# A change to a kernel

A Trainium2 kernel in raw Bass. Each change is traced through the code before it is run; then its result is given, and at the end why.

## The inputs

From the reference program:

~~~python
D_MODEL = 1024
BATCH = 1
SEQ = 512
DEPTH = 2
MLA_HEADS = 8
MLA_NOPE = 64
MLA_ROPE = 32
MLA_V = 64
MLA_Q_RANK = 768
MLA_KV_RANK = 256
DSA_HEADS = 4
DSA_DIM = 64
IDX_HEADS = 8
IDX_DIM = 32
DSA_TOPK_MAX = 256
RET_HEADS = 4
RET_DK = 64
RET_DV = 64
RET_CHUNK = 128
D_FF = 4 * D_MODEL
ROPE_THETA = 10000.0
EPS = 1e-6
Q_BLOCK = 128
MIX_WIDTH = MLA_HEADS * MLA_V + DSA_HEADS * DSA_DIM + RET_HEADS * RET_DV
MLA_COLS = (MLA_Q_RANK, MLA_KV_RANK, MLA_ROPE)
DSA_COLS = (DSA_HEADS * DSA_DIM, DSA_DIM, DSA_DIM, IDX_HEADS * IDX_DIM, IDX_DIM, IDX_HEADS)
RET_COLS = (RET_HEADS * RET_DK, RET_HEADS * RET_DK, RET_HEADS * RET_DV, RET_HEADS * RET_DV)
SPLITS = MLA_COLS + DSA_COLS + RET_COLS
IN_WIDTH = sum(SPLITS)
HEAD_DIM = 64
N_GDN = 6
N_NSA = 6
N_NSA_KV = 2
NSA_REP = N_NSA // N_NSA_KV
N_SB = 4
D_GDN = N_GDN * HEAD_DIM
D_NSA = N_NSA * HEAD_DIM
D_NSA_KV = N_NSA_KV * HEAD_DIM
D_SB = N_SB * HEAD_DIM
D_MIX = D_GDN + D_NSA + D_SB
GDN_CONV = 4
GDN_CHUNK = 64
def setup_inputs(seed=0):
    out = dict(first_inputs(seed))
    for name, value in second_inputs(seed + 1).items():
        if name != "x":
            out[name + "_2"] = value
    return out
def setup_inputs(seed=0):
    import zlib
    import numpy as np
    out = dict(_drawn_inputs(seed))
    spreads = {}
    factors = {'g_q': 6.91,
     'ln_mix_2': 4.99,
     'gdn_norm_2': 25.567,
     'nsa_pe_k_2': 8.0,
     'nsa_norm_2': 64.0,
     'sb_norm_2': 64.0,
     'ln_ffn_2': 7.472,
     'ln_ple_2': 64.0,
     'ple_norm_2': 185.747,
     'ln_final_2': 169.628,
     'nsa_pe_v_2': 8.0}
    for name, (base, spread) in spreads.items():
        noise = np.random.default_rng([zlib.crc32(name.encode()), seed]).standard_normal(out[name].shape)
        drawn = base * np.exp(spread * noise) if base else spread * noise
        out[name] = jnp.asarray(drawn.astype(out[name].dtype))
    for name, factor in factors.items():
        out[name] = (out[name] * factor).astype(out[name].dtype)
    return out
~~~

## The kernel

This version passes the check below. Parts that the changes do not touch are left out, as marked.

~~~python
import math
from contextlib import ExitStack, contextmanager
import numpy as np
import concourse.bass as bass
from concourse import mybir
from concourse.alu_op_type import AluOpType as ALU
F32 = mybir.dt.float32
F32R = mybir.dt.float32r
I32 = mybir.dt.int32
ACT = mybir.ActivationFunctionType
AX = mybir.AxisListType
P = 128
SEQ = 512
TT = SEQ // P
DM = 1024
# ... lines 16 to 19 left out
BANK = 512
# ... lines 21 to 43 left out
GDN_H, NSA_H, NSA_G, SB_H = 6, 6, 2, 4
# ... lines 45 to 69 left out
def chunks_of(rows, cols, width=512, deep=4, row0=0, col0=0):
# ... lines 71 to 81 left out
B_WEIGHTS = [
# ... lines 83 to 87 left out
    ("w_up", chunks_of(DM, B_HALF)), ("w_up", chunks_of(DM, B_HALF, col0=D_FF2)),
    ("w_down", chunks_of(B_HALF, DM)),
    ("w_up", chunks_of(DM, B_HALF, col0=B_HALF)), ("w_up", chunks_of(DM, B_HALF, col0=D_FF2 + B_HALF)),
    ("w_down", chunks_of(B_HALF, DM, row0=B_HALF // P)),
    ("w_ple", chunks_of(D_PLE, DM)), ("w_ple_gate", chunks_of(DM, DM)),
# ... lines 93 to 96 left out
def tensor(nc, name, shape, dt, **where):
    NAMES[name] = NAMES.get(name, 0) + 1
    return nc.sbuf_tensor(name if NAMES[name] == 1 else f"{name}_{NAMES[name]}", shape, dt, **where)
class Steps:
    def __init__(self, engine, sem):
        self.engine, self.sem, self.count = engine, sem, 0
    def __call__(self, instruction):
# ... lines 104 to 109 stand in the diff
        self.n_stage = 0
# ... lines 111 to 117 stand in the diff
    def sb(self, name, shape, dt=F32):
        return self.ctx.enter_context(tensor(self.nc, name, shape, dt))
    @contextmanager
    def stage(self, name, *signals):
# ... lines 122 to 129 stand in the diff
            nc.release_semaphore(s)
        self.old = sems
# ... lines 132 to 134 left out
        for _ in range(n):
            self.nc.tensor.transpose(self.ps[:, bank, 0:P], self.ident, self.ident)
    def plan_loads(self, drams):
        self.queue, self.offsets, self.slots = [], [], []
        for prefix, weights, slot0 in (("a_", A_WEIGHTS, 0), ("b_", B_WEIGHTS, 1)):
            base = len(self.queue) - slot0
            for l in range(DEPTH):
                at = {}
                for name, chunks in weights:
                    for k, kt, n, w in chunks:
                        self.slots.append((len(self.queue) - base) % RING)
# ... lines 146 to 151 left out
    def in_slot(self, i):
        return [j for j in range(i + 1) if self.slots[j] == self.slots[i]]
    def load_up_to(self, sp, end, first=0, slot_read=None):
        for i in range(self.loaded, min(end, self.end)):
            before = self.in_slot(i)[:-1]
            if slot_read is not None and before and before[-1] >= first:
                slot_read(sp, before[-1])
# ... lines 159 to 161 left out
            sp.dma_start(self.ring[:, self.slots[i], 0:kt * w], src).then_inc(self.slot_full[self.slots[i]], 16)
        self.loaded = max(self.loaded, min(end, self.end))
    def chunk(self, i):
        _, (_, kt, _, w), _ = self.queue[i]
# ... lines 166 to 171 stand in the diff
            self.nc.sync.sem_clear(s)
    def layers(self, n):
        for l in range(n):
            with ExitStack() as ctx:
                yield l, ctx
def x_root(c, pool, half, i, meaned, count):
    nc = c.nc
    nc.gpsimd.tensor_scalar(c.x_rstd[:, i], c.x_ssq[:], 1.0 / DM, EPS, ALU.mult, ALU.add).then_inc(meaned, 1)
    pool.wait_ge(meaned, count)
    return nc.gpsimd.tensor_tensor(c.x_rstd[:, i], c.x_rstd[:, i], half[:, 0:TT], ALU.pow)
class SplitWeights:
    def __init__(self, core, ctx, name, n_chunks, hi_made, lo_made, gain=None):
        self.c, self.hi_made, self.lo_made, self.gain = core, hi_made, lo_made, gain or {}
        self.first, self.n = core.used, n_chunks
        self.plan = [q[1] for q in core.queue[self.first:self.first + n_chunks]]
        self.tiles = [0]
        for k, kt, n, w in self.plan:
            self.tiles.append(self.tiles[-1] + kt)
        self.buf = ctx.enter_context(tensor(core.nc, name + "whl", [P, 2, 2, CHUNK], F32R, side="right"))
        core.used += n_chunks
# ... lines 192 to 200 left out
        src, g, row = self.c.chunk(self.first + j), self.gain.get(j), self.plan[j][0]
# ... lines 202 to 210 left out
        src, g, row = self.c.chunk(self.first + j), self.gain.get(j), self.plan[j][0]
# ... lines 212 to 220 left out
    def slot_read(self, sp, i):
        sp.wait_ge(self.lo_made, self.tiles[i - self.first + 1])
    def load(self, sp):
        self.c.load_up_to(sp, self.first + self.n + RING, self.first, self.slot_read)
# ... lines 225 to 231 left out
def norm_transpose(c, name, src, groups, gain, half, hl, load=None):
    nc = c.nc
    G = len(groups)
    with ExitStack() as ctx:
        sb = lambda n, s: ctx.enter_context(tensor(nc, name + n, s, F32))
        xn, junk = sb("xn", [P, TT, DM]), sb("junk", [P, DM])
        ssq, rstd = sb("ssq", [P, TT, G]), sb("rstd", [P, TT, G])
        with c.stage(name, "squares", "mean", "rstd", "rows", "turned", "kept", "arrived") as (
                block, squares, mean, rstd_ready, rows, turned, kept, arrived):
            if load is not None:
                @block.sync
                def _(sp):
                    sp.dma_start(*load).then_inc(arrived, 16)
                    sp.wait_ge(arrived, 16)
            @block.scalar
            def _(act):
                n = 0
                for t in range(TT):
                    for g, (a, w) in enumerate(groups):
                        if n:
                            act.wait_ge(squares, n)
                        nc.scalar.activation(junk[:, a:a + w], src[:, t, a:a + w], ACT.Square,
                                             accum_out=ssq[:, t, g:g + 1]).then_inc(squares, 1)
                        n += 1
                for k in range(8):
                    act.wait_ge(turned, k + 1)
                    nc.scalar.activation(hl[:, 0, k, :], c.banks(k), ACT.Copy,
                                         scale=gain[:, k:k + 1]).then_inc(kept, 1)
            @block.gpsimd
            def _(pool):
                for t in range(TT):
                    pool.wait_ge(squares, G * (t + 1))
                    for g, (a, w) in enumerate(groups):
                        nc.gpsimd.tensor_scalar(ssq[:, t, g:g + 1], ssq[:, t, g:g + 1], 1.0 / w, EPS,
                                                ALU.mult, ALU.add).then_inc(mean, 1)
                    pool.wait_ge(mean, G * (t + 1))
                    nc.gpsimd.tensor_tensor(rstd[:, t, :], ssq[:, t, :], half[:, 0:G],
                                            ALU.pow).then_inc(rstd_ready, 1)
# ... lines 270 to 282 left out
            def _(pe):
                for t in range(TT):
                    pe.wait_ge(rows, G * (t + 1))
                    for k in range(8):
                        ins = nc.tensor.transpose(c.ps[:, k, t * P:(t + 1) * P],
                                                  xn[:, t, k * P:(k + 1) * P], c.ident)
                        if t == TT - 1:
                            ins.then_inc(turned, 1)
# ... lines 291 to 307 left out
        def _(sp):
            w.load(sp)
# ... lines 310 to 350 left out
        def _(act):
            made = 0
            for n, parts in enumerate(cols):
                while made < min(parts[-1] + 2, at):
                    w.make_hi(act, made)
                    made += 1
                keep(act, n, True)
        @block.vector
        def _(dve):
            made = 0
            for n, parts in enumerate(cols):
                while made < min(parts[-1] + 2, at):
                    w.make_lo(dve, made)
                    made += 1
                keep(dve, n, False)
class SplitKeys:
    def __init__(self, hi, lo):
        self.hi, self.lo = hi, lo
class QuerySplit:
    def __init__(self, nc, qT, qhl, n):
        self.nc, self.qT, self.qhl, self.n = nc, qT, qhl, n
# ... lines 372 to 375 left out
        r, to = slice(HD * (f % 2), HD * (f % 2 + 1)), slice(HD * (1 - f % 2), HD * (2 - f % 2))
# ... lines 377 to 393 left out
            def _(pool):
                also_pool(pool, made)
# ... lines 396 to 453 left out
        def _(pe):
            for k in range(n):
                for t in range(TT):
                    ins = nc.tensor.transpose(c.ps[:, k, t * P:(t + 1) * P], src(t, k), c.ident)
                ins.then_inc(turned, 1)
        @block.scalar
        def _(act):
            for k in range(n):
                act.wait_ge(turned, k + 1)
                nc.scalar.copy(hl[:, 0, k, :], c.banks(k)).then_inc(his, 1)
        @block.vector
        def _(dve):
            for k in range(n):
                dve.wait_ge(his, k + 1)
                nc.vector.tensor_tensor(hl[:, 1, k, :], c.banks(k), hl[:, 0, k, :].bitcast(F32), ALU.subtract)
# ... lines 469 to 478 left out
            def _(sp):
                w.load(sp)
# ... lines 481 to 543 left out
class TokenSplit:
    def __init__(self, c, hl, src, turned, his, los):
        self.c, self.hl, self.src = c, hl, src
        self.turned, self.his, self.los = turned, his, los
# ... lines 548 to 571 left out
class ResidualNorm:
    def __init__(self, c, w, parts, aT, k0, x, split, sems, free, ready, scaled=None):
        self.c, self.w, self.parts, self.aT, self.k0, self.x, self.split = c, w, parts, aT, k0, x, split
        self.filled, self.added, self.squares, self.meaned, self.rooted, self.rows = sems
        self.free, self.ready = free, ready
        self.k_tiles = sum(w.plan[j][1] for j in parts[0])
        self.ssq, self.rstd, self.junk, self.xn, self.half = scaled or (None,) * 5
    def piece(self, pe, n, j, t):
        w, c = self.w, self.c
        row, kt, _, width = w.plan[j]
# ... lines 582 to 606 left out
        _, _, n0, width = self.w.plan[self.parts[n][0]]
# ... lines 608 to 610 left out
    def square(self, act, n, t):
        act.wait_ge(self.added, n * TT + t + 1)
        if n or t:
            act.wait_ge(self.squares, n * TT + t)
        self.c.nc.scalar.activation(self.junk, self.x[:, t, n * BANK:(n + 1) * BANK], ACT.Square,
                                    accum_out=self.ssq[:, t, n:n + 1]).then_inc(self.squares, 1)
    def mean(self, dve, t):
        dve.wait_ge(self.squares, TT + t + 1)
# ... lines 619 to 625 left out
    def scale(self, dve, t):
# ... lines 627 to 629 left out
        self.c.nc.vector.tensor_scalar(self.xn[:, t % 2, :], self.x[:, t, :], self.rstd[:, t, :],
                                     DM ** 0.5, ALU.mult, ALU.mult).then_inc(self.rows, 1)
# ... lines 632 to 688 left out
    def tensor(self, pe):
        for n, parts in enumerate(self.parts):
            for j in parts:
                for t in range(TT):
                    self.piece(pe, n, j, t)
# ... lines 694 to 704 left out
class Projection:
    def __init__(self, c, w, cols, aT, out, sems, free, ready, rstd=None, bank=None, act_tiles=(0, 2)):
        self.c, self.w, self.cols, self.aT, self.out, self.rstd = c, w, cols, aT, out, rstd
        self.bank = bank or (lambda n, t: (n % 2) * TT + t)
        self.filled, self.act_kept, self.dve_kept = sems
        self.free, self.ready = free, ready
        self.act_tiles = act_tiles
        self.dve_tiles = tuple(t for t in range(TT) if t not in act_tiles)
    def piece(self, pe, n, j, t):
        w, c = self.w, self.c
        row, kt, _, width = w.plan[j]
# ... lines 716 to 767 left out
    sb = sin.unsqueeze(2).broadcast_to(shape)
# ... lines 769 to 781 left out
    def __init__(self, c, rows, qiT, kiT, rel, tmp, score, best, cos, sin, sems):
        self.c, self.rows, self.qiT, self.kiT, self.rel, self.tmp = c, rows, qiT, kiT, rel, tmp
        self.score, self.best, self.cos, self.sin = score, best, cos, sin
        self.roped, self.turned, self.act_kept, self.dve_kept, self.dots, self.rectified, self.summed, self.step = sems
        self.units = [(t, h) for t in range(1, TT) for h in range(IDX_H)]
        self.steps = 0
# ... lines 788 to 851 left out
        for _ in range(n):
# ... lines 853 to 877 left out
def projections_a(c, hl, gains, half, proj, q, kcat, cos32, sin32, scratch, score, best, small_loads):
# ... lines 879 to 884 left out
    junk, tmp = flat[:, 0:DM], flat[:, DM:2 * DM]
# ... lines 886 to 889 left out
    with ExitStack() as ctx:
        sb = lambda n, s: ctx.enter_context(tensor(nc, "ain_" + n, s, F32))
        ssq, rstd = sb("ssq", [P, 3 * TT]), sb("rstd", [P, 3 * TT])
        with c.stage("ain", "hi", "lo", "x_turned", "x_his", "x_los", "squares", "meaned", "rooted", "in_filled",
# ... lines 894 to 966 left out
            def _(sp):
                small_loads(sp, arrived)
                w.load(sp)
                sp.wait_ge(arrived, 32)
# ... lines 971 to 997 left out
            def _(act):
# ... lines 999 to 1009 left out
                for n in range(n_in):
# ... lines 1011 to 1019 left out
                    if n == 3:
                        act.wait_ge(in_dve, 3)
                        for t in range(TT):
                            for g, (a, width) in enumerate(((A_CQ, Q_RANK), (A_CKV, KV_RANK))):
                                act.wait_ge(squares, TT + 2 * t + g)
                                nc.scalar.activation(junk[:, 0:width], proj[:, t, a:a + width], ACT.Square,
                                                     accum_out=ssq[:, TT * (1 + g) + t:TT * (1 + g) + t + 1]
                                                     ).then_inc(squares, 1)
# ... lines 1028 to 1038 left out
            def _(pool):
                pool.wait_ge(squares, TT)
# ... lines 1041 to 1047 left out
                pool.wait_ge(squares, 3 * TT)
# ... lines 1049 to 1104 left out
class DeltaGates:
    def __init__(self, c, zab, rows, half, qkv, g, a, e, ea, norm, sq, sems):
        self.c, self.zab, self.rows, self.half, self.qkv, self.g = c, zab, rows, half, qkv, g
        self.a, self.e, self.ea, self.norm, self.sq = a, e, ea, norm, sq
        (self.logits, self.magnitudes, self.betas, self.decays, self.sums, self.shifted, self.exps, self.squared,
         self.summed, self.powered, self.normed, self.step) = sems
        W = GDN_H * HD
        self.q4, self.k4, self.v4 = (qkv[:, :, i * W:(i + 1) * W].rearrange("p t (h d) -> p t h d", d=HD)
                                     for i in range(3))
# ... lines 1114 to 1207 left out
        sb = lambda n, s: ctx.enter_context(tensor(nc, "bin_" + n, s, F32))
# ... lines 1209 to 1333 left out
            def _(sp):
                small_loads(sp, arrived)
                w.load(sp)
                sp.wait_ge(arrived, 32)
# ... lines 1338 to 1498 left out
class ReluSquared:
    def __init__(self, c, w, j0, i, F, hl, u, r, y, sems, free):
        self.c, self.w, self.j0, self.base, self.F, self.hl = c, w, j0, i * F, F, hl
        self.u, self.r, self.y, self.free, self.n_group = u, r, y, free, i * F // 4
        self.filled, self.relu_done, self.squared, self.his, self.los = sems
    def tensor(self, pe):
        w, c, hl = self.w, self.c, self.hl
# ... lines 1506 to 1547 left out
    def vector(self, dve):
        for g in range(self.F // 4):
# ... lines 1550 to 1558 left out
                if f >= 2:
                    self.low(dve, f - 2)
# ... lines 1561 to 1567 stand in the diff
    with ExitStack() as ctx:
        sb = lambda n, s: ctx.enter_context(tensor(nc, "aff_" + n, s, F32))
        ssq, rstd, junk = sb("ssq", [P, TT, 2]), sb("rstd", [P, TT, 1]), sb("junk", [P, BANK])
        xn = y[:].rearrange("p f s -> p (f s)").rearrange("p (b n) -> p b n", b=2)
        with c.stage("aff", "hi", "lo", "mix_turned", "mix_his", "mix_los", "out_filled", "out_added", "squares",
# ... lines 1573 to 1575 left out
                block, hi_made, lo_made, mix_turned, mix_his, mix_los, out_filled, out_added, squares,
# ... lines 1577 to 1579 left out
            gains = {j: gain for j0 in ups for j in range(j0, j0 + 8)}
            w = SplitWeights(c, ctx, "aff_", 36, hi_made, lo_made, gains)
# ... lines 1582 to 1604 left out
                                lambda pe, n, t, k, i=i: pe.wait_ge(u_los, i * F + k + 1) if n == t == 0 else None)
                    for i in range(2)]
# ... lines 1607 to 1612 stand in the diff
                    mixed.turn(t)
                out.tensor(pe)
                for i in range(2):
                    up[i].tensor(pe)
                    down[i].tensor(pe)
                pe.wait_ge(down1_added, 1)
                c.stay_busy(pe, 0, 40)
            @block.scalar
            def _(act):
# ... lines 1622 to 1624 left out
                w.make_hi(act, 1)
                out.scalar(act)
# ... lines 1627 to 1633 stand in the diff
                    nc.scalar.activation(y[:, 0:2, :].rearrange("p f s -> p (f s)"), x[:, t, :], ACT.Square,
                                         accum_out=c.x_ssq[:, t:t + 1]).then_inc(end_squares, 1)
# ... lines 1636 to 1642 stand in the diff
            def _(dve):
                w.make_lo(dve, 0)
                for t in range(TT):
                    mixed.low(dve, t)
                w.make_lo(dve, 1)
                out.vector(dve)
                for i in range(2):
                    up[i].vector(dve)
                    down[i].vector(dve)
class ConvGate:
    def __init__(self, c, w, j0, i, F, hl, weight, u, acc, silus, sems, free):
        self.c, self.w, self.j0, self.i, self.F, self.hl, self.weight = c, w, j0, i, F, hl, weight
        self.u, self.acc, self.silus, self.free = u, acc, silus, free
        self.filled, self.convolved, self.step, self.silud, self.timed, self.his, self.los = sems
        widths = [w.plan[j][3] // P for j in range(j0, j0 + 12, 2)]
        self.sizes = widths
        self.starts = [sum(widths[:g]) for g in range(len(widths))]
        self.base, self.all = i * F, 2 * i * F
    def tensor(self, pe):
        w, c, hl = self.w, self.c, self.hl
# ... lines 1663 to 1740 left out
class LayerTail:
    def __init__(self, c, w, j_ple, j_gate, x, hl, split, pT, p_sb, ple, gate, tmp, ssq, rstd, junk, half, row,
                 row_dram, sems):
        self.c, self.w, self.j_ple, self.j_gate, self.x, self.hl, self.split = c, w, j_ple, j_gate, x, hl, split
        self.pT, self.p_sb, self.ple, self.gate, self.tmp = pT, p_sb, ple, gate, tmp
        self.ssq, self.rstd, self.junk, self.half, self.row, self.row_dram = ssq, rstd, junk, half, row, row_dram
        (self.p_here, self.p_turned, self.p_his, self.p_los, self.ple_filled, self.ple_kept, self.squares,
         self.meaned, self.rooted, self.normed, self.gate_filled, self.gated, self.product_made, self.done, self.row_here) = sems
# ... lines 1749 to 1823 left out
    def square(self, act, i, src, t):
        if i:
            act.wait_ge(self.squares, i)
        self.c.nc.scalar.activation(self.junk, src[:, t, :], ACT.Square, accum_out=self.ssq[:, i:i + 1]
                                    ).then_inc(self.squares, 1)
# ... lines 1829 to 1837 left out
    def scalar(self, act):
        w = self.w
        for t in range(TT):
            self.keep_ple(act, 0, t)
            if t == 0:
                self.c.nc.scalar.dma_start(self.row, self.row_dram).then_inc(self.row_here, 16)
# ... lines 1844 to 1864 left out
    def square_x(self, act, t):
        act.wait_ge(self.done, TT + t + 1)
        act.wait_ge(self.squares, 2 * TT + t)
        self.c.nc.scalar.activation(self.junk, self.x[:, t, :], ACT.Square, accum_out=self.c.x_ssq[:, t:t + 1]
                                    ).then_inc(self.squares, 1)
    def gpsimd(self, pool):
        pool.wait_ge(self.squares, 2 * TT)
        self.c.nc.gpsimd.tensor_scalar(self.rstd, self.ssq, 1.0 / DM, EPS, ALU.mult, ALU.add).then_inc(self.meaned, 1)
        pool.wait_ge(self.meaned, 1)
        self.c.nc.gpsimd.tensor_tensor(self.rstd, self.rstd, self.half[:, 0:2 * TT], ALU.pow).then_inc(self.rooted, 2)
        pool.wait_ge(self.squares, 3 * TT)
        x_root(self.c, pool, self.half, 0, self.meaned, 2)
    def vector(self, dve):
# ... lines 1878 to 1890 left out
        for n in range(2):
            w.make_lo(dve, self.j_gate + 2 * n + 3) if n == 0 else None
            for t in range(TT):
# ... lines 1894 to 1900 left out
                                        ).then_inc(self.product_made, 1)
                dve.wait_ge(self.product_made, i + 1)
# ... lines 1903 to 1909 stand in the diff
    with ExitStack() as ctx:
        sb = lambda n, s: ctx.enter_context(tensor(nc, "bff_" + n, s, F32))
# ... lines 1912 to 1915 left out
        junk = flat(silus, 4, 2)
        p_sb = flat(silus, 8, 2).rearrange("p (t n) -> p t n", t=TT)
        with c.stage("bff", "hi", "lo", "mix_turned", "mix_his", "mix_los", "out_filled", "out_added", "squares",
# ... lines 1919 to 1923 left out
                block, hi_made, lo_made, mix_turned, mix_his, mix_los, out_filled, out_added, squares,
# ... lines 1925 to 1930 left out
            gains = {j: cols["ln_ffn"] for j0 in ups for j in range(j0, j0 + 12)}
# ... lines 1932 to 1962 left out
            tail = LayerTail(c, w, j_ple, j_gate, x, hl, plain, pT, p_sb, ple, acc, flat(silus, 6, 2).rearrange(
                                 "p (b n) -> p b n", b=2), ssq2[:], rstd2[:], junk, half, ple_row[:], row_dram,
                             (p_here, p_turned, p_his, p_los, ple_filled, ple_kept, squares2, meaned2, rooted2,
                              normed_ple, gate_filled, gated, product_made, done, row_here))
            tail.sums = down[1]
# ... lines 1968 to 1973 stand in the diff
                    mixed.turn(t)
# ... lines 1975 to 2005 left out
            def _(pool):
                out.gpsimd(pool)
                up[0].gpsimd(pool)
                up[1].gpsimd(pool)
                tail.gpsimd(pool)
# ... lines 2011 to 2033 left out
    sb = sin.unsqueeze(2).broadcast_to(shape)
# ... lines 2035 to 2043 left out
class AttentionHead:
    def __init__(self, scores, values, masks, out, gate=None, mask_products=lambda t: None):
        self.scores, self.values, self.masks, self.out, self.gate = scores, values, masks, out, gate
        self.mask_products = mask_products
def softmax_attention(c, name, heads, meanwhile=None, beside=None, ready=None):
# ... lines 2049 to 2051 left out
    with ExitStack() as ctx:
        sb = lambda n, s: ctx.enter_context(tensor(nc, name + n, s, F32))
# ... lines 2054 to 2056 left out
        with c.stage(name, "scores", "maxed", "probs", "turned", "probsT", "outs", "kept", "step", "pool_step",
# ... lines 2058 to 2061 left out
                def _(pool):
                    meanwhile(pool, Steps(pool, pool_step))
# ... lines 2064 to 2132 left out
            def _(act):
                for i in range(U + 3):
                    if i < U:
# ... lines 2136 to 2142 left out
                        nc.scalar.activation(p[:, i % 3, 0:nk], c.ps[:, i % 4, 0:nk], ACT.Exp,
                                             bias=negmax[:, i % 8:i % 8 + 1],
                                             accum_out=rsum[:, h % 4, t:t + 1]).then_inc(probs, 1)
# ... lines 2146 to 2152 left out
def retention(c, name, qT, kT, v, decay, out, gate, g_ret, var, beside, queries):
    nc = c.nc
    with ExitStack() as ctx:
        sb = lambda n, s: ctx.enter_context(tensor(nc, name + n, s, F32))
        inner = sb("inner", [P, RET_H, TT, SEQ])
        sq, warm = sb("sq", [P, RET_H, TT, HD]), sb("warm", [P, 1])
        with c.stage(name, "dots", "inners", "outs", "kept", "step", "squares", "q_his", "q_los") as (
                block, dots, inners, outs, kept, step_sem, squares, q_his, q_los):
# ... lines 2161 to 2191 left out
            def _(dve):
# ... lines 2193 to 2204 left out
                for h in range(RET_H):
                    dve.wait_ge(squares, h + 1)
                    nc.vector.tensor_reduce(var[:, :, h], sq[:, h], AX.X, ALU.add)
            @block.gpsimd
            def _(pool):
                for t in range(TT):
                    nc.gpsimd.tensor_tensor(gate[:, t], gate[:, t], g_ret, ALU.mult)
            @block.scalar
            def _(act):
# ... lines 2214 to 2217 left out
                for h in range(RET_H):
                    act.wait_ge(outs, h + 1)
                    o = c.ps[:, 6 + h % 2, 0:TT * HD].rearrange("p (t d) -> p t d", t=TT)
                    nc.scalar.activation(sq[:, h], o, ACT.Square).then_inc(squares, 1)
# ... lines 2222 to 2229 left out
def head_norm(c, name, src, heads, gain, dst, half, center=False, gate=None, scratch=None):
    nc = c.nc
    shape = [P, TT, heads, HD]
    with ExitStack() as ctx:
        sb = lambda n, s: ctx.enter_context(tensor(nc, name + n, s, F32))
        y, sq = scratch or (sb("y", shape)[:], sb("sq", shape)[:])
        mean, ssq = sb("mean", [P, TT, heads]), sb("ssq", [P, TT, heads])[:]
# ... lines 2237 to 2239 left out
            def _(pool):
                pool.wait_ge(summed, 1)
                nc.gpsimd.tensor_scalar(ssq, ssq, 1.0 / HD, EPS, ALU.mult, ALU.add).then_inc(power, 1)
                pool.wait_ge(power, 1)
                nc.gpsimd.tensor_tensor(
                    ssq, ssq, half[:, 0:1].unsqueeze(2).broadcast_to([P, TT, heads]),
                    ALU.pow).then_inc(rstd, 1)
# ... lines 2247 to 2265 left out
class RotationTables:
    def __init__(self, c, ctx, name, pos_i, inv, cos, sin, sems):
        sb = lambda m, s: ctx.enter_context(tensor(c.nc, name + m, s, F32))
        self.c, self.pos_i, self.inv, self.cos, self.sin = c, pos_i, inv, cos, sin
        self.pos, self.ang, self.k, self.wrap = (sb("pos", [P, TT]), sb("ang", [P, TT, HD // 2]),
                                                 sb("k", [P, TT, HD // 2]), sb("wrap", [P, TT, HD // 2]))
        self.step, self.angles, self.made = sems
# ... lines 2273 to 2303 left out
def conv_gemm(c, name, hl, widths, taps, weight, acc, silu_out, times=None):
# ... lines 2305 to 2310 left out
    with ExitStack() as ctx, c.stage(name, "hi", "lo", "filled", "convolved", "silus", "step", "timed",
# ... lines 2312 to 2315 left out
        def _(sp):
            w.load(sp)
# ... lines 2318 to 2390 left out
        if F < blocks:
            @block.gpsimd
            def _(pool):
                pool.wait_ge(silus, F)
                for f in range(F, blocks):
                    m = f - F
                    pool.wait_ge(convolved, f + 1)
                    nc.gpsimd.tensor_tensor(silu_out(m), silu_out(m), acc[:, f % 4, :],
# ... lines 2399 to 2425 stand in the diff
        self.squared, self.summed, self.powered = sems
        self.shape = list(src.shape)
# ... lines 2428 to 2432 left out
    def weigh(self, dve, t):
        dve.wait_ge(self.summed, 1)
        self.nc.vector.tensor_tensor(self.src[:, t], self.src[:, t], self.gain.broadcast_to([P] + self.shape[2:]),
# ... lines 2436 to 2648 left out
def delta_scan(c, name, g, XT, attnT, qeT, vb, minus_wT, vn, out, z4, half):
# ... lines 2650 to 2656 left out
    with ExitStack() as ctx:
        sb = lambda n, s: ctx.enter_context(tensor(nc, name + n, s, F32))
        S, faded = sb("S", [P, 2, A, P]), sb("faded", [P, A, HD])
        sq, ssq = sb("sq", [P, 2, H, HD]), sb("ssq", [P, TT, H])
        with c.stage(name, "ws", "ws_kept", "news", "news_kept", "outs", "outs_kept", "grown", "states", "cleared",
# ... lines 2662 to 2707 left out
            def _(act):
# ... lines 2709 to 2711 left out
                for t in range(TT):
# ... lines 2713 to 2716 left out
                    nc.scalar.activation(sq[:, t % 2], o, ACT.Square).then_inc(squared, 1)
# ... lines 2718 to 2736 left out
            def _(dve):
# ... lines 2738 to 2742 left out
                for t in range(TT):
# ... lines 2744 to 2749 left out
                    if t == TT - 1:
                        total(t)
                        last = out[:, t]
                        dve.wait_ge(outs_kept, TT)
                        nc.vector.tensor_tensor(last, last, z4[:, t], ALU.mult).then_inc(gated, 1)
# ... lines 2755 to 2776 left out
def turned_and_compressed(c, name, turns, pads, w2, pe_tiles, kv2T, qT, queries, gates, out, mask_product):
# ... lines 2778 to 2783 left out
    first = c.used
# ... lines 2785 to 2789 left out
    with ExitStack() as ctx:
        sb = lambda n, s: ctx.enter_context(tensor(nc, name + n, s, F32))
# ... lines 2792 to 2798 left out
        with c.stage(name, "turned", "act_kept", "dve_kept", "pe_here", "biased", "silus", "small", "small_kept",
# ... lines 2800 to 2816 left out
            def _(pool):
                for at, pad in enumerate([kc[:], vc[:], s[:]] + pads):
                    if at:
                        pool.wait_ge(padded, at)
                    nc.gpsimd.memset(pad, 0.0).then_inc(padded, 1)
            @block.sync
            def _(sp):
                c.load_up_to(sp, first + 2 + RING, first, lambda sp, i: sp.wait_ge(c.chunk_used, i + 1))
# ... lines 2825 to 3026 left out
def stick_breaking(c, name, qT, kT, v, out, other):
# ... lines 3028 to 3030 left out
    with ExitStack() as ctx:
        sb = lambda n, s: ctx.enter_context(tensor(nc, name + n, s, F32))
        e = sb("e", [P, 2, SEQ])
        sp_, A = sb("sp", [P, 2, TT, SEQ]), sb("A", [P, 2, 2, SEQ])
        aT = sb("aT", [P, 2, TT, SEQ])
        z, hide = sb("z", [P, 3, SEQ]), sb("hide", [P, SEQ])
        xo, gain, half = other
# ... lines 3038 to 3206 left out
    first = list(cols)
# ... lines 3208 to 3232 left out
def first_block(c, d, cst, layers=DEPTH):
# ... lines 3234 to 3239 left out
    cos64 = cst("cos64").rearrange("p (t d) -> p t d", t=TT)
    sin64 = cst("sin64").rearrange("p (t d) -> p t d", t=TT)
# ... lines 3242 to 3247 stand in the diff
        g_ret = sb("g_ret", [P, RET_H * RET_D])
        def small_loads(sp, arrived):
            layer = lambda n: d[n][l:l + 1].rearrange("a p n -> p (a n)")
            sp.dma_start(gains[:], layer("a_gains")).then_inc(arrived, 16)
            sp.dma_start(g_ret[:], d["g_ret"][l:l + 1, :].broadcast_to([P, RET_H * RET_D])).then_inc(arrived, 16)
        with ExitStack() as ctx2, ExitStack() as right:
            hl = split_tile(right)
            sb2 = lambda n, s: ctx2.enter_context(tensor(nc, "a_" + n, s, F32))
            mix = sb2("mix", [P, TT, DM])
# ... lines 3257 to 3260 left out
            with ExitStack() as ctx3:
# ... lines 3262 to 3295 left out
            with ExitStack() as ctx3:
# ... lines 3297 to 3325 left out
                sparse = [AttentionHead(lambda t, h=h: [(qbhl[:, h // 2, h % 2, t * P:(t + 1) * P], kbhi[:, 0:(t + 1) * P]),
# ... lines 3327 to 3330 left out
                                        mix[:, :, o_b + h * DSA_D:o_b + (h + 1) * DSA_D],
                                        mask_products=lambda t: (identr[:], search.mask(t) if t else causalr[:]))
                          for h in range(DSA_H)]
                softmax_attention(c, "dsa", sparse,
                                  lambda pool, step: group_norm(nc, pool, step, out4, heads(A_RG, RET_H, RET_D),
# ... lines 3336 to 3347 stand in the diff
        where[n] = (at, at + w)
        at += w
# ... lines 3350 to 3352 left out
B_ROWS, B_NROWS = spans([("a_log", GDN_H), ("dt_bias", GDN_H), ("gdn_norm", HD), ("nsa_norm", HD),
                         ("sb_norm", HD)])
def second_block(c, d, cst, pos_i, layers=DEPTH):
    nc = c.nc
    x = c.x
    split_tile = lambda ctx: ctx.enter_context(tensor(nc, f"b_hl{c.n_stage}", [P, 2, 8, SEQ], F32R, side="right"))
    of = lambda hl: (lambda half, k: hl[:, half, k, :])
# ... lines 3360 to 3365 stand in the diff
        cos, sin = cosb[:], sinb[:]
        for l, ctx in c.layers(layers):
            sb = lambda n, s: ctx.enter_context(tensor(nc, "b_" + n, s, F32))
            cols_t, rows_t = sb("cols", [P, B_NCOLS]), sb("rows", [P, B_NROWS])
            cols = {n: cols_t[:, a:b] for n, (a, b) in B_COLS.items()}
            rows = {n: rows_t[:, a:b] for n, (a, b) in B_ROWS.items()}
            def small_loads(sp, arrived):
                sp.dma_start(cols_t[:], d["b_cols"][l:l + 1].rearrange("a p n -> p (a n)")).then_inc(arrived, 16)
                sp.dma_start(rows_t[:], d["b_rows"][l:l + 1, 0:B_NROWS].broadcast_to([P, B_NROWS])
                             ).then_inc(arrived, 16)
            with ExitStack() as left, ExitStack() as right:
                mix = left.enter_context(tensor(nc, "b_mix", [P, TT, DM], F32))
                with ExitStack() as mid:
# ... lines 3379 to 3381 left out
                    with ExitStack() as inner:
                        proj = inner.enter_context(tensor(nc, "b_proj", [P, TT, B_ATT], F32))
                        hl = split_tile(right)
                        with tensor(nc, "b_sT", [P, 4, SEQ], F32) as sT:
                            projections_b(c, hl, cols, rows, half, proj, zab, qkv, g, sT, mix, cos, sin, pos_i, small_loads,
                                          c.x_rstd[:, 0 if l else 1])
# ... lines 3388 to 3393 stand in the diff
                with ExitStack() as last:
                    sb1 = lambda n, s, dt=F32: last.enter_context(tensor(nc, "b_" + n, s, dt))
# ... lines 3396 to 3398 left out
                with ExitStack() as last:
                    sb1 = lambda n, s, dt=F32: last.enter_context(tensor(nc, "b_" + n, s, dt))
                    sb1("shift2", [P, 8])
                    ple, ple_row = sb1("ple", [P, TT, DM]), sb1("ple_row", [P, DM])
                    sb1("under_acc", [P, 2 * F * SEQ - (TT + 1) * DM + 4 * SEQ])
                    pT = sb1("pT", [P, 2, D_PLE // P, SEQ], F32R)
                    sb1("under_silus", [P, F * SEQ - 2 * D_PLE // P * SEQ])
# ... lines 3406 to 3412 stand in the diff
    o_n = GDN_H * HD
    o_s = o_n + NSA_H * HD
    gates = proj[:, :, B_GATE:B_GATE + 3 * NSA_H]
    out_n = mix[:, :, o_n:o_n + NSA_H * HD].rearrange("p t (h d) -> p t h d", d=HD)
    out_s = mix[:, :, o_s:o_s + SB_H * HD].rearrange("p t (h d) -> p t h d", d=HD)
    with ExitStack() as ctx:
        sb = lambda n, s: ctx.enter_context(tensor(nc, "b_" + n, s, F32))
        sqT, skT = sb("sqT", [P, SB_H // 2, SEQ]), sb("skT", [P, SB_H // 2, SEQ])
        with ExitStack() as ctx1:
# ... lines 3422 to 3457 left out
def gated_delta(c, mix, zab, qkv, g, rows, half):
# ... lines 3459 to 3463 left out
    with ExitStack() as ctx:
        sb = lambda n, s: ctx.enter_context(tensor(nc, "b_" + n, s, F32))
# ... lines 3466 to 3473 left out
        for src, dst in ((qkv[:, :, W:2 * W], kT), (qkv[:, :, 0:W], qT), (g["kb"], kbT), (g["qe"], qeT)):
# ... lines 3475 to 3496 left out
        with ExitStack() as ctx1:
            sb1 = lambda n, s: ctx1.enter_context(tensor(nc, "b_" + n, s, F32))
            sq, ssq = sb1("sbsq", [P, TT, SB_H, HD])[:], sb1("sbssq", [P, TT, SB_H])[:]
            delta_inverse(c, "dinv", g, kT, kbT, qT, LT, attnT, dec, half_X, half_XT, XT,
                          packed(hT[:, 0:2, :], 4), packed(hT[:, 2:6, :], 8),
                          lambda sems: HeadNorm(nc, out_s, rows["sb_norm"].unsqueeze(1), half, sq, ssq, sems), z4,
# ... lines 3503 to 3505 left out
def program(nc, d, out):
    ctx = ExitStack()
    (_, where_a), (_, where_b) = shape_constants()
    width = lambda w: max(b for _, b in w.values())
    with ctx:
        c = Core(nc, ctx)
        pos = c.sb("pos_i", [P, TT], I32)
        for which, where in (("a", where_a), ("b", where_b)):
            with nc.sbuf_tensor("const_" + which, [P, width(where)], F32) as ct:
# ... lines 3515 to 3518 left out
                    def _(sp):
                        sp.dma_start(ct[:], d["const_" + which]).then_inc(arrived, 16)
                        if which == "a":
                            sp.dma_start(c.x[:], d["x"]).then_inc(arrived, 16)
                        else:
                            sp.dma_start(pos[:], d["positions"]).then_inc(arrived, 16)
                        sp.wait_ge(arrived, 32)
# ... lines 3526 to 3529 left out
                gain = c.ring[:, 0, 0:DM]
                with c.stage("final_" + which, "arrived") as (block, arrived):
                    @block.sync
                    def _(sp):
                        i = "ab".index(which)
                        sp.dma_start(gain, d["finals"][i:i + 1, :].broadcast_to([P, DM])).then_inc(arrived, 16)
                        sp.wait_ge(arrived, 16)
# ... lines 3537 to 3539 left out
            def _(sp):
                sp.dma_start(out.rearrange("(t p) n -> p t n", p=P), c.x[:]).then_inc(stored, 16)
                sp.wait_ge(stored, 16)
# ... lines 3543 to 3553 left out
    (const_a, _), (const_b, _) = shape_constants()
# ... lines 3555 to 3590 left out
~~~

## The check

Each version is built for the chip and then run in the instruction-level simulator with its race detector on. The run must end, and the outputs must be finite and agree with the reference within bounds. A version can fail by a data race, a semaphore race, a deadlock, NaN or inf, wrong values, a read of memory that it has not written, or a refusal by the build. The simulator fills memory that was never written with NaN and refuses most reads of bytes that still belong to an earlier tile. The race detector takes semaphore waits and drains, with what follows from them, as order. Queue order serves between TensorE's matmuls and transposes, except in the row-tile case below; on another engine it does not order a compute instruction's write after an earlier compute instruction's read, whatever the distance. It also counts as data races, when nothing orders them, two engines on one PSUM bank and 32-partition quadrant, reads included; two matmuls from different row tiles of one tiling mode into one bank and quadrant; and two Pool instructions in which different Q7 cores both read or both write the same 16 partitions, the cores being counted from each operand's start partition. A wait on an engine's compute instruction covers its earlier compute instructions. Most reads of SBUF or PSUM bytes last written under another tensor's name are refused, padding included.

## Change 1, to the kernel above

~~~diff
--- before.py
+++ after.py
@@ -104,6 +104,12 @@
         self.count += 1
         instruction.then_inc(self.sem, 1)
         self.engine.wait_ge(self.sem, self.count)
+PASSED = ("load_a", "final_a", "load_b", "final_b", "store")
+class SyncAlone:
+    def __init__(self, nc):
+        self.nc = nc
+    def sync(self, body):
+        body(self.nc.sync)
 class Core:
     def __init__(self, nc, ctx):
         self.nc, self.ctx, self.old = nc, ctx, []
@@ -111,7 +117,10 @@
         self.ps = ctx.enter_context(nc.psum_tensor("ps", [P, 8, BANK], F32))
         self.x = self.sb("x", [P, TT, DM])
         self.x_ssq = self.sb("x_ssq", [P, TT])
-        self.x_rstd = self.sb("x_rstd", [P, 2, TT])
+        self.x_rstd, self.half = self.sb("x_rstd", [P, 2, TT]), self.sb("half", [P, TT])
+        nc.gpsimd.memset(self.half[:], -0.5)
+        self.gain_here = ctx.enter_context(nc.semaphore("gain_here"))
+        self.passed = []
         self.ring = self.sb("ring", [P, RING, CHUNK])
         self.slot_full = [ctx.enter_context(nc.semaphore(f"slot{i}_full")) for i in range(RING)]
         self.chunk_used = ctx.enter_context(nc.semaphore("chunk_used"))
@@ -122,8 +131,16 @@
         nc = self.nc
         self.n_stage += 1
         sems = [nc.alloc_semaphore(name=f"{name}{self.n_stage}_{s}") for s in signals]
-        with nc.Block() as block:
-            yield (block, *sems)
+        if name in PASSED:
+            yield (SyncAlone(nc), *sems)
+            self.passed += sems
+            if name != "store":
+                return
+            sems = [self.gain_here]
+        else:
+            with nc.Block() as block:
+                yield (block, *sems)
+        sems, self.passed = sems + self.passed, []
         for s in sems:
             nc.sync.sem_clear(s)
         for s in self.old:
@@ -166,6 +183,12 @@
         return self.ring[:, self.slots[i], 0:kt * w].rearrange("p (k n) -> p k n", n=w)
     def wait_chunk(self, engine, i):
         engine.wait_ge(self.slot_full[self.slots[i]], 16 * len(self.in_slot(i)))
+    def load_gain(self, drams, i):
+        self.gain = self.ring[:, 0, DM:2 * DM]
+        def load(sp, w):
+            w.slot_read(sp, [j for j in range(w.first, w.first + w.n) if self.slots[j] == 0][-1])
+            sp.dma_start(self.gain, drams["finals"][i:i + 1, :].broadcast_to([P, DM])).then_inc(self.gain_here, 16)
+        return load
     def all_used(self):
         assert self.used == self.loaded == len(self.queue)
         for s in self.slot_full + [self.chunk_used]:
@@ -1561,7 +1584,7 @@
             self.w.make_lo(dve, j + 3)
         self.low(dve, self.F - 2)
         self.low(dve, self.F - 1)
-def out_and_feed_forward(c, mix, hl, gain, half, u, r, y, last):
+def out_and_feed_forward(c, mix, hl, gain, half, u, r, y, load_final):
     nc = c.nc
     x = c.x
     F = A_HALF // P
@@ -1607,6 +1630,8 @@
             @block.sync
             def _(sp):
                 w.load(sp)
+                if load_final:
+                    load_final(sp, w)
             @block.tensor
             def _(pe):
                 for t in range(TT):
@@ -1627,7 +1652,7 @@
                 for i in range(2):
                     up[i].scalar(act)
                     down[i].scalar(act)
-                for t in range(TT if last else 0):
+                for t in range(TT if load_final else 0):
                     act.wait_ge(down1_added, TT + t + 1)
                     if t:
                         act.wait_ge(end_squares, t)
@@ -1636,7 +1661,7 @@
             @block.gpsimd
             def _(pool):
                 out.gpsimd(pool)
-                if last:
+                if load_final:
                     pool.wait_ge(end_squares, TT)
                     x_root(c, pool, half, 0, end_mean, 1)
             @block.vector
@@ -1903,7 +1928,7 @@
                 nc.vector.tensor_tensor(self.x[:, t, cols], self.x[:, t, cols], self.tmp[:, i % 2, :], ALU.add
                                         ).then_inc(self.done, 1)
 def out_and_conv_feed_forward(c, mix, hl, cols, rows, half, p_dram, u, acc, silus, ple, pT, ple_row,
-                              row_dram):
+                              row_dram, load_final):
     nc = c.nc
     x = c.x
     F = B_HALF // P
@@ -1968,6 +1993,8 @@
             @block.sync
             def _(sp):
                 w.load(sp)
+                if load_final:
+                    load_final(sp, w)
             @block.tensor
             def _(pe):
                 for t in range(TT):
@@ -2399,27 +2426,25 @@
                                             ALU.mult).then_inc(timed, 1)
 def rows_norm(c, name, src, gain, half, out):
     nc = c.nc
-    with ExitStack() as ctx:
-        junk = ctx.enter_context(tensor(nc, name + "junk", [P, DM], F32))
-        with c.stage(name, "squares", "mean", "rows") as (block, squares, mean, rows):
-            @block.vector
-            def _(dve):
-                for t in range(TT):
-                    nc.vector.scalar_tensor_tensor(out=out[:, t, :], in0=src[:, t, :], scalar=c.x_rstd[:, 0, t:t + 1],
-                                                   in1=gain, op0=ALU.mult, op1=ALU.mult).then_inc(rows, 1)
-            if name == "finala":
-                @block.scalar
-                def _(act):
-                    for t in range(TT):
-                        act.wait_ge(rows, t + 1)
-                        if t:
-                            act.wait_ge(squares, t)
-                        nc.scalar.activation(junk[:], out[:, t, :], ACT.Square, accum_out=c.x_ssq[:, t:t + 1]
-                                             ).then_inc(squares, 1)
-                @block.gpsimd
-                def _(pool):
-                    pool.wait_ge(squares, TT)
-                    x_root(c, pool, half, 1, mean, 1)
+    n = 1 if name == "finala" else 2
+    squares, mean, rows = (nc.alloc_semaphore(name=f"{name}_{s}") for s in ("squares", "mean", "rows"))
+    with tensor(nc, name + "junk", [P, DM], F32) as junk:
+        nc.vector.wait_ge(c.gain_here, 16 * n)
+        for t in range(TT):
+            nc.vector.scalar_tensor_tensor(out=out[:, t, :], in0=src[:, t, :], scalar=c.x_rstd[:, 0, t:t + 1],
+                                           in1=c.gain, op0=ALU.mult, op1=ALU.mult).then_inc(rows, 1)
+        if n == 1:
+            for t in range(TT):
+                nc.scalar.wait_ge(rows, t + 1)
+                if t:
+                    nc.scalar.wait_ge(squares, t)
+                nc.scalar.activation(junk[:], out[:, t, :], ACT.Square, accum_out=c.x_ssq[:, t:t + 1]
+                                     ).then_inc(squares, 1)
+            nc.gpsimd.wait_ge(squares, TT)
+            x_root(c, nc.gpsimd, c.half, 1, mean, 1)
+        else:
+            nc.sync.wait_ge(rows, TT)
+    c.passed += [squares, mean, rows]
 class HeadNorm:
     def __init__(self, nc, src, gain, half, sq, ssq, sems):
         self.nc, self.src, self.gain, self.half, self.sq, self.ssq = nc, src, gain, half, sq, ssq
@@ -3242,6 +3267,9 @@
     decay = cst("decay").rearrange("p (h u) -> p h u", h=RET_H)
     half = cst("half")
     c.plan_loads(d)
+    nc.scalar.wait_ge(c.passed[0], 16)
+    c.load_up_to(nc.scalar, 2)
+    nc.all_engine_barrier()
     for l, ctx in c.layers(layers):
         sb = lambda n, s: ctx.enter_context(tensor(nc, "a_" + n, s, F32))
         gains = sb("gains", [P, 24])
@@ -3336,12 +3364,13 @@
                                                                 var[:], half),
                                   lambda dve, done, i: queries.low(dve, done, i // 4 + 1) if i in (0, 4, 8) else None,
                                   lambda pe, done, h: pe.wait_ge(done, h) if h else None)
+        load_final = c.load_gain(d, 0) if l == layers - 1 else None
         with ExitStack() as right:
             hl = split_tile(right)
             with tensor(nc, "a_shift", [P, 24], F32), \
                     tensor(nc, "a_u", [P, 2, A_HALF // P, SEQ], F32R) as u, \
                     tensor(nc, "a_r", [P, 4, SEQ], F32) as r, tensor(nc, "a_y", [P, 4, SEQ], F32) as y:
-                out_and_feed_forward(c, mix, hl, gains[:, 16:24], half, u, r, y, l == layers - 1)
+                out_and_feed_forward(c, mix, hl, gains[:, 16:24], half, u, r, y, load_final)
 def spans(sizes):
     at, where = 0, {}
     for n, w in sizes:
@@ -3360,6 +3389,7 @@
     c.cst = cst
     half = cst("half")
     c.end = len(c.queue)
+    nc.all_engine_barrier()
     with ExitStack() as ctx0:
         cosb = ctx0.enter_context(tensor(nc, "b_cos", [P, TT, HD // 2], F32))
         sinb = ctx0.enter_context(tensor(nc, "b_sin", [P, TT, HD // 2], F32))
@@ -3388,6 +3418,7 @@
                         right.close()
                         attentions(c, proj, mix, rows, cols, half)
                     gated_delta(c, mix, zab, qkv, g, rows, half)
+                load_final = c.load_gain(d, 1) if l == layers - 1 else None
                 hl = split_tile(right)
                 left.close()
                 F = B_HALF // P
@@ -3406,7 +3437,7 @@
                     out_and_conv_feed_forward(c, mix, hl, cols, rows, half,
                                               d["p"][l:l + 1].rearrange("a p t n -> p (a t) n"),
                                               u, acc, silus, ple, pT, ple_row,
-                                              d["b_rows"][l:l + 1, B_NROWS:].broadcast_to([P, DM]))
+                                              d["b_rows"][l:l + 1, B_NROWS:].broadcast_to([P, DM]), load_final)
         c.all_used()
 def attentions(c, proj, mix, rows, cols, half):
     nc = c.nc
~~~

### Trace

1. The hunks, in order.
- `PASSED` and `SyncAlone`: five stages emit their sync bodies directly on `nc.sync`, with no Block.
- `Core`: adds `half` [128, 4] F32 written by a Pool memset, semaphore `gain_here`, and list `passed`.
- `stage`: passed stages keep their semaphores in `passed`. The next Block stage clears them, and "store" also clears `gain_here`.
- `load_gain`: a DMA into `ring[:, 0, DM:2*DM]`, incrementing `gain_here` by 16.
- Both feed-forwards: `load_final(sp, w)` runs after `w.load(sp)`, and in `out_and_feed_forward` `last` becomes `load_final`.
- `rows_norm`: bare engine instructions, three new semaphores, `c.gain` and `c.half`.
- `first_block`: Activation waits on `c.passed[0]` for 16, loads two chunks, then comes a barrier.
- `second_block`: a barrier after `c.end`. `load_gain` is called for the last layer of each block.

2. Does the memset of `half` reach its reader? `nc.gpsimd.memset(self.half[:], -0.5)` stands in `Core.__init__`. The reader is `x_root(c, nc.gpsimd, c.half, 1, mean, 1)`, which slices `half[:, 0:TT]`, all four written columns. Between them stand `nc.all_engine_barrier()` in `first_block` and every Block of block a. The operands are SBUF only, legal for Pool. The order holds.

3. Start-up. Stage "load_a" calls its body at once on SP. It issues `sp.dma_start(ct[:], ...)` with +16 on `arrived`, then, because `which == "a"`, `sp.dma_start(c.x[:], d["x"])` with +16 on the same `arrived`. No wait stands between them. SP then runs `sp.wait_ge(arrived, 32)`. The generator does `self.passed += sems` and returns, so `passed[0]` is this `arrived`. The stage's header line is left out, but both increments and SP's wait name `arrived`.

4. What does the new Activation wait mean? It is `nc.scalar.wait_ge(c.passed[0], 16)`. Activation has no barrier before it in the printed text; the barrier follows it. Both SP DMAs can therefore be in flight when it polls. The value goes from 0 to 32 with contributions of 16 from each DMA. If the constants finish first, their sixteen meet the wait. If x finishes first, its sixteen meet it. Eight engine completions from each would also meet it. The Trainium skill's DMA page says that completion is not FIFO per issuing engine, and that with two DMAs in flight on one semaphore, early completions of the second fill the first one's count. So issue order on SP does not say which increment releases the wait.

5. Does any line remove that ambiguity? SP's wait for 32 comes after both DMAs and does not hold Activation. Activation next runs `c.load_up_to(nc.scalar, 2)`, chunks 0 and 1, into `ring` with `slot_full[0]` and `slot_full[1]`. Those bytes are neither constants nor x, so no data depends on which DMA won. The data would be right on every schedule. The wait itself is still met by different increments, and nothing before it closes that.

6. The two chunks. Before them `loaded` is 0. The loop takes i = 0 and 1; `in_slot(i)[:-1]` is empty, so no slot wait is needed. Afterwards `loaded` is 2 and the first `w.load(sp)` starts at 2. `wait_chunk` for 0 asks 16 on `slot_full[0]`, matching one DMA. A later reload of slot 0 is from SP and goes through `slot_read`, which waits on `lo_made`, itself after the first chunk arrived. No second increment overlaps the first there.

7. The gain load. `w.slot_read(sp, ...)` waits for `lo_made` to reach the tile count through the last chunk in slot 0. The pieces of `make_lo` are left out, so its order behind `make_hi` is not visible here; ordinary loads use the same condition for overwriting a slot. CHUNK is not printed, but `chunks_of` has defaults of width 512 and deep 4, which suggests 2048 columns, so `DM:2*DM` would fit. `final_a` still loads `ring[:, 0, 0:DM]`, disjoint from the gain's half. Block b begins at slot 1 through `slot0 = 1`. The cut that `self.end` makes on prefetch is left out.

8. The gain's reader. For finala n is 1, and DVE waits `gain_here >= 16`. For finalb n is 2, and it waits 32. The second DMA is issued only after `second_block`'s barrier, which follows DVE's first wait, so these two increments do not mix. `gain_here` is cleared in "store" by SP after `nc.sync.wait_ge(rows, TT)`; the fourth row follows DVE's wait. That clear is ordered.

9. `rows_norm` for a, by trips. t=0: DVE writes row 0, `rows` 1; Activation waits 1 and squares. t=1: it waits `rows` 2 and `squares` 1 before reusing `junk`. t=3: `rows` 4, `squares` 3, giving 4. Pool waits 4; `x_root` makes `mean` 1 and waits for it. The final pow has no increment, but `nc.all_engine_barrier()` follows before block b. The Tile notes describe such barriers as drain plus wait, so the later reader of `x_rstd[:, 1]` is ordered.

10. Can load_b overwrite something live? Its `sp.dma_start(ct[:], ...)` may run beside finala, since no Block remains between them. Readers of the old constants ended with block a's last Block, and `rows_norm` now uses `c.half`. `finalajunk` lies above const_a, so it would be hit only if const_b were wider. The widths come from `shape_constants`, whose tables are left out. This stays an open possibility, without a printed line to close or prove it.

11. The deferred clears. `passed` after finala holds the final_a `arrived`, `squares`, `mean` and `rows`, then load_b's `arrived`. They are cleared after block b's first Block, behind the barrier. load_a's `arrived` is cleared after stage "ain", long after Activation's wait. These clears are ordered; only the wait for 16 in step 4 is ambiguous.

12. Weighing. The ambiguous wait is in the start-up code, is met before everything else, and exists on every schedule because both DMAs feed one semaphore with no wait between. The possible overlap of const_b and `finalajunk` is later and unproven. Values should be right and no cycle of waits was found. The forecast is a semaphore race on load_a's `arrived`; the remaining doubt is whether two DMAs of one queue are taken as ordered increments.

Verdict before the run: it fails with a semaphore race (chance of passing: 30 in 100).

### Result

The version failed with a semaphore race.

~~~text
SemaphoreRace: Activation (I-54) waits for semaphore $106 load_a1_arrived >= 16, which can be met by SP (I-50) (incremented it to 16) and also by SP (I-51) (incremented it to 32): on hardware the wait may pass after either.
~~~

## Trying a fix

Step 4 found this: Activation (I-54) waits for 16 on `load_a1_arrived`, while SP's I-50 and I-51 each add 16, reaching 16 and 32. The repair can make the wait count both increments; asking 32, as SP's own wait does, needs no new semaphore.

~~~diff
--- before.py
+++ after.py
@@ -3268,5 +3268,5 @@
     half = cst("half")
     c.plan_loads(d)
-    nc.scalar.wait_ge(c.passed[0], 16)
+    nc.scalar.wait_ge(c.passed[0], 32)
     c.load_up_to(nc.scalar, 2)
     nc.all_engine_barrier()
~~~

Only the full sum of both transfers reaches 32, so neither can release Activation alone, and the clear still comes behind the barrier. No space is added, and Activation now waits for the same count as SP, which needs nothing from Activation. The remaining doubt is a hidden second fault: if const_b is wider than const_a, its load could meet `finalajunk` while Activation still writes it. That rests on left-out tables. Chance of passing: 77 in 100.

The patched version passed the check.

The run confirms that the count of 32 ends the race and that no second fault stops the check; the version was not run on a chip. The patch removes the ambiguous wait by ordering more than the loads need: it gives up the overlap of the first two chunk loads with the load of `x`, although those loads need neither transfer's data. The forecast's `finalajunk` doubt rested on left-out tables; the pass reports no race there, though the widths are still not printed.

## Why change 1 failed

For a wait for at least a count, an increment outside that count is safe if it is ordered after the wait or after the counted increments. Here the second transfer's is ordered after neither. The rule is the checker's; step 4 gives its hardware ground. Before the change, the printed wait on load_a's `arrived` was SP's own, for the full 32.

By the code, a chip would likely not be harmed (not run): Activation then only loads `c.ring`, and the barrier, which SP reaches after its wait for 32, precedes the readers.

The trace in hindsight. The verdict before the run was right, and step 4 decided it. Step 5 correctly added that no data hangs on which transfer wins.

The doubt in step 12, whether two DMAs of one queue count as ordered increments, is settled by the message: they do not.

Step 3 left the stage header open; the message confirms the semaphore. Steps 6 and 7 rest on left-out lines (`make_lo`, `RING`, `CHUNK`), and step 7 infers the chunk width from defaults. Step 7 also calls the cut by `self.end` left out; `load_up_to` prints it as `min(end, self.end)`, and only its value for block a is not printed. Step 10's possible overlap of const_b and `finalajunk` was never proven. The patched version keeps those lines and passed the check, which says nothing about a chip.

To carry over. When a change adds a wait on a semaphore that two unordered DMAs increment, check whether its value can be met by either one. An increment left out of the count must be ordered after the wait or after the counted increments; otherwise wait for the full total, or give each DMA its own semaphore.
